# A change to a kernel

A Trainium2 kernel in raw Bass. Each change is traced through the code before it is run; then its result is given, and at the end why.

## The inputs

From the reference program:

~~~python
D_MODEL = 1024
BATCH = 1
SEQ = 256
DEPTH = 2
N_MIXERS = 2
N_HEADS = 8
HEAD_DIM = D_MODEL // N_HEADS
DIFF_HALF = HEAD_DIM // 2
MOBA_BLOCK = 256
MOBA_TOPK = 3
Q_BLOCK = 128
D_FF = -(-8 * D_MODEL // (3 * 256)) * 256
N_BUCKETS = 32
MAX_EXACT = N_BUCKETS // 2
MAX_DISTANCE = 2048
N_MOBA_LAYERS = (DEPTH + 1) // 2
N_DIFF_LAYERS = DEPTH // 2
RMS_EPS = 1e-6
NEG_INF = -1e30
DEPTH_2 = 1
N_MIXERS_2 = 3
CONF_CONV_WIDTH = 31
POOL_WINDOWS = (2, 4, 8, 16)
POOL_GROUPS = len(POOL_WINDOWS)
POOL_GROUP_DIM = D_MODEL // POOL_GROUPS
SHORT_CONV_WIDTH = 3
FFN_CONV_WIDTH = 3
D_FF_2 = 2816
LN_EPS = 1e-5
N_A = (DEPTH_2 + N_MIXERS_2 - 1) // N_MIXERS_2
N_B = (DEPTH_2 + N_MIXERS_2 - 2) // N_MIXERS_2
N_C = (DEPTH_2 + N_MIXERS_2 - 3) // N_MIXERS_2
_drawn_inputs = setup_inputs
def setup_inputs(seed=0):
    out = dict(first_inputs(seed))
    for name, value in second_inputs(seed + 1).items():
        if name != "x":
            out[name + "_2"] = value
    return out
def setup_inputs(seed=0):
    import zlib
    import numpy as np
    out = dict(_drawn_inputs(seed))
    spreads = {}
    factors = {'mod_b_2': 2.814,
     'norm_pre_mix_2': 5.671,
     'norm_post_mix_2': 6.04,
     'norm_pre_ffn_2': 4.676,
     'norm_post_ffn_2': 6.213,
     'a_pw1_b_2': 8.0,
     'a_dw_b_2': 7.641,
     'a_ln_g_2': 5.156,
     'a_ln_b_2': 8.0,
     'a_pw2_b_2': 8.0,
     'f_dw_b_2': 8.0}
    for name, (base, spread) in spreads.items():
        noise = np.random.default_rng([zlib.crc32(name.encode()), seed]).standard_normal(out[name].shape)
        drawn = base * np.exp(spread * noise) if base else spread * noise
        out[name] = __import__('jax').numpy.asarray(drawn.astype(out[name].dtype))
    for name, factor in factors.items():
        out[name] = (out[name] * factor).astype(out[name].dtype)
    return out
~~~

## The kernel

This version passes the check below. Parts that the changes do not touch are left out, as marked.

~~~python
from contextlib import ExitStack
import concourse.bass as bass
from concourse import mybir
F32 = mybir.dt.float32
F32R = mybir.dt.float32r
ALU = mybir.AluOpType
ACT = mybir.ActivationFunctionType
AX = mybir.AxisListType
P = 128
S = 256
D = 1024
H = 8
KT = D // P
TT = S // P
FT = 22
FF = FT * P
CONV = 31
NP = 13
EPS, LN_EPS = 1e-6, 1e-5
LAMBDA_INIT = 0.8 - 0.6 * 0.7408182206817179
REL = 384
BLK = 512
NBLK = 6 * D // BLK
PADW = S + CONV - 1
LAST = 5
NORM, PW1B, DWB, LNG, LNB, SUB = 0, 48, 64, 72, 80, 88
FDW, ADW = 89, 89 + 8 * FT
COLS = ADW + CONV * KT
PAR_ROWS = (16, 89, 4 * FT, 4 * FT, 16 * KT, 15 * KT)
USE = {0: (0, 0, 0, 0), 1: (4, 4, 4, 4), 2: (15, 15, 15, 4), 3: (19, 19, 19, 8),
       4: (30, 30, 30, 8), 5: (34, 34, 32, 10)}
ROWS = {0: 0, 1: 8, 2: 30, 3: 38, 5: 60}
STEPS = {1: 0, 3: 22, 4: 44, 5: 52}
HEADS = {0: 0, 2: 8}
GATE_BANK = {0: 1, 1: 2, 2: 2, 3: 2, 4: 2, 5: 2}
NI_A, NI_F, NI_C = H // 2, FT // 2, KT // 2
def build(nc, x, c, rel_bias, ada_w, ada_b, norm_g, moba_w_qkv, moba_w_o, diff_w_qkv, diff_w_o,
          diff_lambda, diff_subln_g, ffn_w_in, ffn_w_out, c_2, mod_w_2, mod_b_2, norm_pre_mix_2,
          norm_post_mix_2, norm_pre_ffn_2, norm_post_ffn_2, a_pw1_w_2, a_pw1_b_2, a_dw_w_2, a_dw_b_2,
          a_ln_g_2, a_ln_b_2, a_pw2_w_2, a_pw2_b_2, f_up_w_2, f_dw_w_2, f_dw_b_2, f_down_w_2,
          bucket_onehot, causal_fill, out):
    with ExitStack() as ctx:
        def sb(name, shape, dt=F32):
            return ctx.enter_context(nc.sbuf_tensor(name, shape, dt))
        def sem(name):
            return ctx.enter_context(nc.semaphore(name))
        rel_rows = nc.dram_tensor("rel_rows", (H, P, REL), F32, kind="Internal").ap()
        raw = sb("raw", [P, 8, D])
        whi = sb("whi", [P, 8, D], F32R)
        wlo = sb("wlo", [P, 8, D], F32R)
        ada_raw = sb("ada_raw", [P, 4, 2, BLK])
        acc = sb("acc", [P, 6 * D])
        xt_eps = sb("xt", [P, TT, D + 1])
        xs_pad = sb("xs", [P, TT, D + 1])
        h_hi = sb("h_hi", [P, KT, S], F32R)
        h_lo = sb("h_lo", [P, KT, S], F32R)
        head_bias = sb("head_bias", [P, H, REL])
        Ga = sb("Ga", [P, D])
        Gf = sb("Gf", [P, D])
        ab_hi = sb("ab_hi", [P, 2, PADW], F32R)
        ab_lo = sb("ab_lo", [P, 2, PADW], F32R)
        mix = sb("mix", [P, 2688])
        cols = sb("cols", [P, COLS])
        csil = sb("csil", [P, 16])
        colA = sb("colA", [P, KT])
        colB = sb("colB", [P, KT])
        taps = sb("taps", [P, 2, 72])
        ident = sb("ident", [P, P])
        ones = sb("ones", [P, P])
        small = sb("small", [P, 96])
        relt = sb("relt", [32, H])
        Y = ctx.enter_context(nc.psum_tensor("Y", [P, 4, 512], F32))
        work = ctx.enter_context(nc.psum_tensor("work", [P, 4, 512], F32))
        xt, xs = xt_eps[:, :, 0:D], xs_pad[:, :, 0:D]
        a_hi, a_lo = ab_hi[:, :, 0:S], ab_lo[:, :, 0:S]
        u_hi, u_lo = ab_hi, ab_lo
        qk = mix[:, 0:512]
        vv = mix[:, 512:1024].rearrange("p (t n) -> p t n", t=TT)
        pr = mix[:, 1024:1792].rearrange("p (c n) -> p c n", c=2)
# ... lines 80 to 101 left out
        par_bank = [Y[:, 3, :], work[:, 0, :], work[:, 1, :], work[:, 2, :], Y[:, 1, :], Y[:, 2, :]]
        mod_bank = {s: Y[:, 3, :] if s == 0 else work[:, 0, :] for s in range(6)}
        ssx, rsx = small[:, 0:2], small[:, 4:6]
        ssy, msy, rsy = small[:, 6:8], small[:, 8:10], small[:, 10:12]
        mhalf, eps2 = small[:, 12:13], small[:, 13:14]
        mmax, mneg = small[:, 14:18], small[:, 18:22]
        msum, mrec = small[:, 22:26], small[:, 26:30]
        lrec = small[:, 30:32]
        sso, mso, rso = small[:, 32:34], small[:, 34:36], small[:, 36:38]
        subg = small[:, 38:39]
        lamv, lame, lamf = small[:, 40:42], small[:, 42:44], small[:, 44:46]
        lneps, ln_ms, ln_rs = small[:, 48:49], small[:, 50:52], small[:, 52:54]
        ld = [sem(f"unit_loaded{u}") for u in range(8)]
        hi = [sem(f"unit_hi{u}") for u in range(8)]
        lo = [sem(f"unit_lo{u}") for u in range(8)]
        used = [sem(f"unit_multiplied{u}") for u in range(8)]
        ada_ld = [sem(f"ada_loaded{k}") for k in range(4)]
        gemv = sem("gemv_steps")
        acc_zero, acc_bias = sem("acc_zero"), [sem(f"acc_bias{n}") for n in range(1, 7)]
        c_loaded, par_loaded, x_loaded = sem("c_loaded"), sem("par_loaded"), sem("x_loaded")
        rel_loaded, rel_mm, rel_row = sem("rel_loaded"), sem("rel_mm"), sem("rel_row")
        rel_stored, bias_loaded = sem("rel_stored"), sem("bias_loaded")
        lam_loaded, lam_seq, lam_exp = sem("lam_loaded"), sem("lam_seq"), sem("lam_exp")
        b2_loaded, gain_loaded = sem("b2_loaded"), sem("gain_loaded")
        id_zero, consts = sem("id_zero"), sem("consts")
        par_T, cols_ready, csil_ready = sem("par_T"), sem("cols_ready"), sem("csil_ready")
        ssx_done, rsx_done = sem("ssx_done"), sem("rsx_done")
        ssy_done, msy_done, rsy_done = sem("ssy_done"), sem("msy_done"), sem("rsy_done")
        xs_ready = sem("xs_ready")
        hT, h32v, h32a, hhi, hlo = sem("hT"), sem("h32v"), sem("h32a"), sem("h_hi_done"), sem("h_lo_done")
        x_ready, y0_done, y_tmp = sem("x_ready"), sem("y0_done"), sem("y_tmp")
        mod_cols, mod_cols_used = sem("mod_cols"), sem("mod_cols_used")
        mod_ga, mod_gf = sem("mod_ga"), sem("mod_gf")
        mod_ga_used, mod_gf_used = sem("mod_ga_used"), sem("mod_gf_used")
# ... lines 136 to 154 left out
        block = ctx.enter_context(nc.Block())
        def need(eng, s, v):
            if not (isinstance(v, int) and v <= 0):
                eng.wait_ge(s, v)
        def sweep(eng, peel, n, s, body):
            for i in range(peel):
                body(i, True)
            end = n - 1 if s == LAST else n
            if end - peel > 1:
                with eng.Fori(peel, end) as i:
                    body(i, True)
            elif end > peel:
                body(peel, True)
            if s == LAST:
                body(n - 1, False)
# ... lines 170 to 176 left out
        def _(sp):
            def load(u, n, src):
                need(sp, hi[u], n)
                need(sp, lo[u], n)
                dst = raw[:, u, :]
                if len(src.shape) == 3:
                    dst = dst.rearrange("p (k n) -> p k n", k=KT)
                sp.dma_start(dst, src).then_inc(ld[u], 16)
            def col_unit(w, at):
                return w[:, bass.ds(at, P)].rearrange("(k p) n -> p k n", p=P)
            def row_unit(w, at):
                return w[bass.ds(at, P), :]
            def unit(s, p, i, j):
                at = i * (2 * P) + j * P
                if s in (0, 2):
                    src = col_unit(qkv_w[s][0], at + p * D) if p < 3 else row_unit(o_w[s][0], at)
                elif s == 4:
                    src = col_unit(a_pw1_w_2[0], at + p * D)
                else:
                    src = col_unit(in_w[s], at + p * FF) if p < 2 else row_unit(out_w[s], at)
                load(2 * p + j, i + USE[s][p], src)
            def pw2_pair(r, p, n):
                for j in range(2):
                    load(2 * p + j, n, row_unit(a_pw2_w_2[0], (2 * r + j) * P))
            def ada_quarters(layer, b, ks):
                m8 = (b + NBLK * layer) * 8
                for k in ks:
                    need(sp, gemv, m8 + (2 * k - 6))
                    sp.dma_start(ada_raw[:, k, :, :],
                                 ada[layer][k * 2 * P:(k + 1) * 2 * P, bass.ds(b * BLK, BLK)]
                                 .rearrange("(k p) n -> p k n", p=P)).then_inc(ada_ld[k], 16)
            def ada_block(layer, b):
                ada_quarters(layer, b, range(4))
            def units(s, slots, i, j):
                for p in slots:
                    unit(s, p, i, j)
            ada_block(0, 0)
            ada_block(0, 1)
            units(0, (0,), 0, 0)
            units(0, (1,), 0, 0)
            ada_block(0, 2)
            ada_block(0, 3)
            units(0, (0, 1, 2), 0, 1)
            units(0, (2,), 0, 0)
            for s in range(LAST + 1):
                more = s < LAST
                if s in (0, 2):
                    def attention_loads(i, j):
                        if isinstance(i, int) and i == NI_A:
                            if more:
                                units(s + 1, (0, 1), 0, j)
                            unit(s, 3, i - 1, j)
                            if more:
                                unit(s + 1, 2, 0, j)
                        else:
                            units(s, (0, 1), i, j)
                            unit(s, 3, i - 1, j)
                            unit(s, 2, i, j)
                        if s == 0 and not (isinstance(i, int) and i == 1):
                            ada_block(0, i * 2 + j)
                    attention_loads(1, 0)
                    attention_loads(1, 1)
                    with sp.Fori(2, NI_A) as i:
                        attention_loads(i, 0)
                        attention_loads(i, 1)
                    attention_loads(NI_A, 0)
                    attention_loads(NI_A, 1)
                elif s == 4:
                    with sp.Fori(1, NI_C) as i:
                        units(4, (0, 1), i, 0)
                        units(4, (0, 1), i, 1)
                    if more:
                        units(5, (0, 1), 0, 0)
                        units(5, (0, 1), 0, 1)
                    pw2_pair(2, 2, USE[4][2] + 1)
                    pw2_pair(3, 3, USE[4][3] + 1)
                    if more:
                        units(5, (2,), 0, 0)
                        units(5, (2,), 0, 1)
                else:
                    def ffn_loads(i, j):
                        if s == 5:
                            if isinstance(i, int) and i <= 4:
                                ada_quarters(2, NBLK - 2 + (i - 1) // 2, ((i - 1) % 2 * 2 + j,))
                        elif isinstance(i, int) and i <= 2:
                            ada_quarters(s // 2, NBLK - 3 + i, (2 * j, 2 * j + 1))
                        else:
# ... lines 264 to 286 left out
            for t in range(TT):
                sp.wait_ge(x_ready, 2 * LAST + t + 1)
                sp.dma_start(out[0, t * P:(t + 1) * P, :], xt[:, t, :]).then_inc(stored, 16)
            sp.wait_ge(stored, 16 * TT)
        @block.gpsimd
        def _(pool):
            def row(src):
                return bass.AP(src.tensor, src.offset, [[0, P], [1, D]])
            def acc_init(n, layer, lo_c, hi_c):
                pool.memset(acc[:, lo_c:hi_c], 0.0).then_inc(acc_zero, 1)
                pool.wait_ge(acc_zero, n)
                bias = ada_b[layer:layer + 1, lo_c:hi_c] if layer < 2 else mod_b_2[0:1, lo_c:hi_c]
                pool.dma_start(acc[0:1, lo_c:hi_c], bias).then_inc(acc_bias[n - 1], 16)
            def gains(layer):
                need(pool, x_ready, 4 * layer)
                post = ((norm_g[layer, 1], norm_g[layer, 3]) if layer < 2
                        else (norm_post_mix_2[0], norm_post_ffn_2[0]))
                for g, src in zip((Ga, Gf), post):
                    pool.dma_start(g[:], row(src)).then_inc(gain_loaded, 16)
                if layer == 2:
                    pool.dma_start(b2row, a_pw2_b_2[0:1, :]).then_inc(b2_loaded, 16)
            def rstd(ss, ms, rs, ss_done, ms_done, rs_done, at, t):
                pool.wait_ge(ss_done, at + 1)
                pool.tensor_scalar(ms[:, t:t + 1], ss[:, t:t + 1], EPS, None, ALU.add).then_inc(ms_done, 1)
                pool.wait_ge(ms_done, at + 1)
                pool.tensor_tensor(rs[:, t:t + 1], ms[:, t:t + 1], mhalf, ALU.pow).then_inc(rs_done, 1)
# ... lines 313 to 315 left out
            pool.affine_select(out=ident[:], in_=ident[:], compare_op=ALU.not_equal, fill=1.0, base=0,
                               pattern=[[-1, P]], channel_multiplier=1).then_inc(consts, 1)
            pool.memset(ones[:], 1.0).then_inc(consts, 1)
            pool.memset(mhalf, -0.5).then_inc(consts, 1)
            pool.memset(eps2, 2 * EPS).then_inc(consts, 1)
# ... lines 321 to 324 left out
            for s in range(LAST + 1):
# ... lines 326 to 330 left out
                elif s < 5:
                    pool.wait_ge(mod_ga, s // 2 + 1)
                    pool.wait_ge(mod_cols, s + 1)
                    acc_init(s + 2, s // 2 + 1, 0, 5 * D)
                if s == 0:
                    pool.wait_ge(rel_row, 1)
                    pool.wait_ge(ada_ld[3], 4 * 16)
                    pool.dma_start(rel_rows, relrow.unsqueeze(1).broadcast_to([H, P, REL])).then_inc(rel_stored, 16)
                    pool.wait_ge(rel_stored, 16)
# ... lines 340 to 343 left out
                if s == 2:
                    def head_rstd(i):
                        for at in range(2 * TT):
                            t = at % TT
                            pool.wait_ge(oss, i * 4 + at + 1)
                            pool.tensor_tensor(mso[:, t:t + 1], sso[:, t:t + 1], eps2, ALU.add).then_inc(oms, 1)
                            pool.wait_ge(oms, i * 4 + at + 1)
                            pool.tensor_tensor(rso[:, t:t + 1], mso[:, t:t + 1], mhalf, ALU.pow)\
                                .then_inc(ors, 1)
# ... lines 353 to 363 left out
        def _(pe):
            def col_product(dst, u, n, early=None, before=None):
                pe.wait_ge(lo[u], n + 1)
                for k in range(KT):
                    if early is not None and k % 2 == 0:
                        pe.wait_ge(hlo, 4 * early + k // 2 + 1)
                    ws = slice(k * P, (k + 1) * P)
                    for m, (w, h) in enumerate(((whi, h_hi), (whi, h_lo), (wlo, h_hi))):
                        mm = pe.matmul(dst, w[:, u, ws], h[:, k, :], start=(k == 0 and m == 0),
                                       stop=(k == KT - 1 and m == 2))
                        if before is not None and k == 0 and m == 0:
                            mm.then_inc(before, 1)
                mm.then_inc(used[u], 1)
            def row_product(a_h, a_l, u, n, first=False, end=False):
                pe.wait_ge(lo[u], n + 1)
                for t in range(TT):
                    ts = slice(t * P, (t + 1) * P)
                    for m, (a, w) in enumerate(((a_h, whi), (a_h, wlo), (a_l, whi))):
                        for f in range(2):
                            mm = pe.matmul(Y[:, 2 * t + f, :], a[:, ts], w[:, u, f * 512:(f + 1) * 512],
                                           start=(first and m == 0), stop=(end and m == 2))
                    if t == 0 and end:
                        mm.then_inc(y0_done, 1)
                mm.then_inc(used[u], 1)
            def mod_columns(s, layer, b0):
                for b in range(b0, b0 + 2 * D // BLK):
                    pe.wait_ge(gemv, 8 * (NBLK * layer + b + 1))
                    for n in range(BLK // P):
                        m, at = (b - b0) * (BLK // P) + n, b * BLK + n * P
                        mm = pe.matmul(mod_bank[s][:, m:m + 1], acc[:, at:at + P], ones[:, 0:1], start=True, stop=True)
                mm.then_inc(mod_cols, 1)
            def mod_first(layer):
                mod_columns(2 * layer, layer, 0)
            def mod_gate(base, bank, done):
                for f in range(2):
                    mm = pe.matmul(work[:, bank + f, :], ones[:], acc[:, base + f * BLK:base + (f + 1) * BLK],
                                   start=True, stop=True)
                mm.then_inc(done, 1)
            def mod_gate_a(layer):
                pe.wait_ge(gemv, 8 * (NBLK * layer + 6))
                mod_gate(2 * D, GATE_BANK[2 * layer], mod_ga)
            def mod_next(layer):
                mod_columns(2 * layer + 1, layer, 3 * D // BLK)
            def mod_gate_f(layer):
                pe.wait_ge(gemv, 8 * NBLK * (layer + 1))
                mod_gate(5 * D, GATE_BANK[2 * layer + 1], mod_gf)
            def pre_norm(s):
                if s == 0:
                    pe.wait_ge(cols_ready, len(PAR_ROWS) - 1)
                else:
                    pe.wait_ge(mod_cols_used, s + 1)
                if s % 2:
                    pe.wait_ge(mod_ga_used, s // 2 + 1)
                for t in range(TT):
                    pe.wait_ge(xs_ready, 2 * s + t + 1)
                    for k in range(KT):
                        at = (k % 2) * S + t * P
                        mm = pe.transpose(work[:, k // 2, at:at + P], xs[:, t, k * P:(k + 1) * P], ident[:])
                        if t == TT - 1 and k % 2:
                            mm.then_inc(hT, 1)
            pe.wait_ge(consts, 6)
            for g, rows in enumerate(PAR_ROWS):
                if g == 0:
                    pe.wait_ge(c_loaded, 32)
                elif g == 1:
                    pe.wait_ge(par_loaded, 16 * 16)
                pe.transpose(par_bank[g][:, 0:rows], prow[0:rows, g, :],
                             ident[0:rows, 0:rows]).then_inc(par_T, 1)
            pe.wait_ge(rel_loaded, 48)
            pe.matmul(Y[0:H, 0, 0:REL], relt[:], onehot, start=True, stop=True).then_inc(rel_mm, 1)
            def attention(s):
                hb, rb, nb, nb3 = HEADS[s], ROWS[s], USE[s][0], USE[s][3]
                def head_out_T(T, n):
                    pe.wait_ge(osn, (T - hb) * 2 + 2)
                    pe.wait_ge(v_ev, n)
                    for t in range(TT):
                        mm = pe.transpose(work[:, 1, S + t * P:S + (t + 1) * P], osc[:, t * P:(t + 1) * P], ident[:])
                    mm.then_inc(oT_mm, 1)
                def probs_T(T, more=True):
                    pe.wait_ge(p_done, T * 2 + 2)
                    pe.wait_ge(q_ev, (T + 2 if more else T + 1))
                    for m in range(3):
                        mm = pe.transpose(work[:, 0, m * P:(m + 1) * P], pr[:, 0, m * P:(m + 1) * P], ident[:])
                    mm.then_inc(pT_mm, 1)
                def head_values(i, j):
                    pe.wait_ge(pT_ev, i * 2 + (hb + j + 1))
                    pe.wait_ge(v_ev, i + (hb // 2 + 1))
                    if s == 2:
                        need(pe, alo, i * 2 + (rb + j))
                    v0, v1 = (vv[:, t, j * P:(j + 1) * P] for t in range(TT))
                    if s == 0:
                        pe.matmul(work[:, 3, 0:P], v0, pT[:, 0:P], start=True, stop=True)
                        pe.matmul(work[:, 3, P:S], v0, pT[:, P:S], start=True, stop=False)
                        mm = pe.matmul(work[:, 3, P:S], v1, pT[:, S:3 * P], start=False, stop=True)
# ... lines 458 to 477 left out
                def values(T, n):
# ... lines 479 to 490 left out
                    mm.then_inc(used[5], 1)
                def w_o(i, j, first=False, end=False):
                    pe.wait_ge(alo, i * 2 + (rb + j + 1))
                    row_product(a_hi[:, j, :], a_lo[:, j, :], 6 + j, i + nb3, first, end)
                def step(i, j):
                    T = i * 2 + (hb + j)
# ... lines 497 to 524 left out
                T = hb + H
# ... lines 526 to 539 left out
            def gated(s):
                rb, fb, nb, nb2 = ROWS[s], STEPS[s], USE[s][0], USE[s][2]
                def down(i, j, first=False, end=False):
                    pe.wait_ge(alo, i * 2 + (rb + j + 1))
                    row_product(a_hi[:, j, :], a_lo[:, j, :], 4 + j, i + nb2, first, end)
# ... lines 545 to 563 left out
                def both(i, more):
                    step(i, 0)
                    step(i, 1)
# ... lines 567 to 572 left out
            def conformer():
                nb, fb = USE[4][0], STEPS[4]
                def conv(i, j):
                    T = i * 2 + j
                    pe.wait_ge(ulo, T + 1)
                    need(pe, conv_done, T - 1)
                    for m in range(NP):
                        pe.wait_ge(diag_done, T * NP + (m + 1))
                        for n, (w, u) in enumerate(((0, u_hi), (0, u_lo), (1, u_hi))):
                            mm = pe.matmul(Y[:, j, 0:S], diag[w][:, m, :], u[:, j, m:m + S],
                                           start=(m == 0 and n == 0), stop=(m == NP - 1 and n == 2))
                        mm.then_inc(diag_used, 1)
                def mean_sum(t, first=False, end=False):
                    pe.wait_ge(conv_done, t + 1)
                    mm = pe.matmul(Y[:, 2, 0:S], ones[:], convT[:, bass.ds(t, 1), :].rearrange("p a n -> p (a n)"),
                                   start=first, stop=end)
                    if end:
                        mm.then_inc(mean_mm, 1)
# ... lines 591 to 605 left out
                def both(i, more):
                    step(i, 0)
                    step(i, 1)
# ... lines 609 to 613 left out
                for t in range(TT):
                    for k in range(2):
                        at = k * S + t * P
                        mm = pe.matmul(Y[:, 3, t:t + 1], xs[:, 0, at:at + P], ones[:, 0:1],
                                       start=(k == 0), stop=(k == 1))
                mm.then_inc(var_mm, 1)
                pe.wait_ge(ln_dg, TT)
                for t in range(TT):
                    mm = pe.matmul(work[:, 1, t * P:(t + 1) * P], ones[:], ln_diag[:, t, :], start=True, stop=True)
                mm.then_inc(lrs_mm, 1)
                mod_gate_a(2)
                pe.wait_ge(b2_loaded, 16)
                pe.wait_ge(lms_done, 1)
                for t in range(TT):
                    for f in range(2):
                        pe.matmul(Y[:, 2 * t + f, :], ones[0:1, :], b2row[:, f * 512:(f + 1) * 512],
                                  start=True, stop=False)
                for k in range(KT):
                    r, j = k // 2, k % 2
                    pe.wait_ge(p_lo, r + 1)
                    row_product(h_hi[:, k, :], h_lo[:, k, :], 4 + 2 * (r % 2) + j,
                                USE[4][2 + r % 2] + r // 2, end=(k == KT - 1))
                mod_next(2)
            for s in range(LAST + 1):
                pre_norm(s)
                if s == 0:
                    pe.wait_ge(csil_ready, 1)
                    mod_first(0)
                if s:
                    pe.wait_ge(x_ready, 2 * s)
                else:
                    pe.wait_ge(rel_row, 1)
                if s in (0, 2):
                    attention(s)
                elif s == 4:
                    conformer()
                else:
                    gated(s)
        @block.scalar
        def _(act):
            def prep(u, n):
                act.wait_ge(ld[u], n * 16 + 16)
                need(act, used[u], n)
                act.activation(whi[:, u, :], raw[:, u, :], ACT.Copy).then_inc(hi[u], 1)
            def pre_stats(s):
                if s == 0:
                    act.wait_ge(consts, 6)
                for t in range(TT):
                    if s == 0:
                        act.wait_ge(x_loaded, 32)
                    else:
                        act.wait_ge(x_ready, 2 * (s - 1) + t + 1)
                    act.activation(xs_pad[:, t, :], xt_eps[:, t, :], ACT.Square, scale=D ** -0.5,
                                   accum_out=ssx[:, t:t + 1]).then_inc(ssx_done, 1)
            def params(dst, src, s):
                act.dma_start(dst, src).then_inc(s, 16)
            def rows(src):
                return src.rearrange("a (r p) -> (a r) p", p=P)
# ... lines 672 to 675 left out
            act.wait_ge(par_T, 1)
            act.activation(csil[:], par_bank[0][:, 0:16], ACT.Silu).then_inc(csil_ready, 1)
            pre = [norm_g[0, 0:1], norm_g[0, 2:3], norm_g[1, 0:1], norm_g[1, 2:3], norm_pre_mix_2,
                   norm_pre_ffn_2, a_pw1_b_2, a_dw_b_2, a_ln_g_2, a_ln_b_2, diff_subln_g]
# ... lines 680 to 705 left out
            def pre_norm(s):
                if s:
                    pre_stats(s)
                act.wait_ge(mod_cols_used, s + 1)
                def scaled(b):
                    act.wait_ge(hT, 4 * s + b + 1)
                    for k in (2 * b, 2 * b + 1):
                        bank = work[:, b, (k % 2) * S:(k % 2 + 1) * S]
                        a = act.activation(bank, bank, ACT.Identity, scale=colA[:, k:k + 1],
                                           bias=colB[:, k:k + 1])
                    a.then_inc(h32a, 1)
                def high(b):
                    act.wait_ge((h32v, h32a)[b % 2], 2 * s + b // 2 + 1)
                    act.activation(h_hi[:, 2 * b:2 * b + 2, :].rearrange("p k n -> p (k n)"), work[:, b, :],
                                   ACT.Copy).then_inc(hhi, 1)
                scaled(1)
                high(0)
                high(1)
                scaled(3)
                high(2)
                high(3)
            def post_norm(s, u, n):
                for t in range(TT):
                    if t == 0:
                        act.wait_ge(y0_done, s + 1)
                    else:
                        act.wait_ge(used[u], n + 1)
                    act.activation(xs[:, t, :], Y[:, 2 * t:2 * t + 2, :].rearrange("p a b -> p (a b)"),
                                   ACT.Square, scale=D ** -0.5,
                                   accum_out=ssy[:, t:t + 1]).then_inc(ssy_done, 1)
            def attention(s):
                hb, rb, nb, nb3 = HEADS[s], ROWS[s], USE[s][0], USE[s][3]
                ne = 2 if s == 0 else 4
                def probs_T(T):
                    act.wait_ge(pT_mm, T + 1)
                    need(act, pv_mm, T)
                    act.activation(pT, work[:, 0, 0:3 * P], ACT.Copy).then_inc(pT_ev, 1)
                def out_hi(i, j):
                    if s == 0:
                        act.wait_ge(pv_mm, i * 2 + (hb + j + 1))
                        src, by = work[:, 3, 0:S], 1.0
                    else:
                        act.wait_ge(oT_mm, i * 2 + (j + 1))
                        src, by = work[:, 1, S:2 * S], subg
                    need(act, used[6 + j], i + nb3)
                    act.activation(a_hi[:, j, :], src, ACT.Copy, scale=by).then_inc(ahi, 1)
                def squares(T):
                    act.wait_ge(ocp, T - hb + 1)
                    for t in range(TT):
                        need(act, oT_mm, T - hb)
                        act.activation(osc[:, t * P:(t + 1) * P], oraw[:, t * P:(t + 1) * P], ACT.Square,
                                       scale=0.125, accum_out=sso[:, t:t + 1]).then_inc(oss, 1)
                def step(i, j, more):
                    T = i * 2 + (hb + j)
# ... lines 760 to 793 left out
                def both(i, more):
                    step(i, 0, more)
                    step(i, 1, more)
# ... lines 797 to 801 left out
                T = hb + H
# ... lines 803 to 808 left out
            def gated(s):
                rb, fb, nb, nb2 = ROWS[s], STEPS[s], USE[s][0], USE[s][2]
                gate = gate_of[s]
                def step(i, j, more):
                    start = isinstance(i, int) and i == 0
                    F = i * 2 + (fb + j)
# ... lines 815 to 836 left out
                def both(i, more):
                    step(i, 0, more)
                    step(i, 1, more)
                sweep(act, 1, NI_F, s, both)
            def conformer():
# ... lines 842 to 848 left out
                def step(i, j, more):
                    start = isinstance(i, int) and i == 0
                    T = i * 2 + j
                    F = T + fb
# ... lines 853 to 872 left out
                def both(i, more):
                    step(i, 0, more)
                    step(i, 1, more)
# ... lines 876 to 898 left out
            for s in range(LAST + 1):
# ... lines 900 to 906 left out
                if s in (0, 2):
                    attention(s)
                    post_norm(s, 7, USE[s][3] + NI_A - 1)
                elif s == 4:
                    conformer()
                    post_norm(s, 7, USE[4][3] + 1)
                else:
                    gated(s)
                    post_norm(s, 5, USE[s][2] + NI_F - 1)
        @block.vector
        def _(dve):
            def prep(u, n):
                dve.wait_ge(hi[u], n + 1)
                dve.tensor_tensor(wlo[:, u, :], raw[:, u, :], whi[:, u, :].bitcast(F32),
                                  ALU.subtract).then_inc(lo[u], 1)
            def gemv_step(layer, b, q):
                k, m = q // 2, b + NBLK * layer
                if q % 2 == 0:
                    dve.wait_ge(ada_ld[k], m * 16 + 16)
                if q:
                    dve.wait_ge(gemv, m * 8 + q)
                at = acc[:, bass.ds(b * BLK, BLK)]
                ccol = (8 if layer == 2 else 0) + q
                dve.scalar_tensor_tensor(at, ada_raw[:, k, q % 2, :], csil[:, ccol:ccol + 1], at,
                                         ALU.mult, ALU.add).then_inc(gemv, 1)
            def gemv_start(n):
                dve.wait_ge(acc_bias[n - 1], 16)
            def columns(s):
                dve.wait_ge(mod_cols, s + 1)
                dve.wait_ge(cols_ready, len(PAR_ROWS) - 1)
                dve.scalar_tensor_tensor(colA[:], mod_bank[s][:, KT:2 * KT], 1.0,
                                         cols[:, NORM + KT * s:NORM + KT * (s + 1)], ALU.add, ALU.mult)
                dve.tensor_copy(colB[:], mod_bank[s][:, 0:KT]).then_inc(mod_cols_used, 1)
            def pre_norm(s):
                if s:
                    for t in range(TT):
                        dve.wait_ge(rsx_done, 2 * s + t + 1)
                        dve.tensor_scalar(xs[:, t, :], xt[:, t, :], rsx[:, t:t + 1], None,
                                          ALU.mult).then_inc(xs_ready, 1)
                dve.wait_ge(mod_cols_used, s + 1)
                for b in (0, 2):
                    dve.wait_ge(hT, 4 * s + b + 1)
                    for k in (2 * b, 2 * b + 1):
                        bank = work[:, b, (k % 2) * S:(k % 2 + 1) * S]
                        v = dve.tensor_scalar(bank, bank, colA[:, k:k + 1], colB[:, k:k + 1], ALU.mult, ALU.add)
                    v.then_inc(h32v, 1)
                for b in range(4):
                    dve.wait_ge(hhi, 4 * s + b + 1)
                    hs = slice(2 * b, 2 * b + 2)
                    dve.tensor_tensor(h_lo[:, hs, :].rearrange("p k n -> p (k n)"), work[:, b, :],
                                      h_hi[:, hs, :].rearrange("p k n -> p (k n)").bitcast(F32),
                                      ALU.subtract).then_inc(hlo, 1)
            gemv_start(1)
            dve.wait_ge(csil_ready, 1)
            for b in range(4):
                for q in range(KT):
                    gemv_step(0, b, q)
                if b == 2:
                    dve.wait_ge(rel_mm, 1)
                    dve.tensor_tensor(relrow, Y[0:H, 0, 0:REL], relrow, ALU.add).then_inc(rel_row, 1)
                if b > 1:
                    prep(2 * b - 4, 0)
            def gate_a(s):
                dve.wait_ge(mod_ga, s // 2 + 1)
                dve.wait_ge(gain_loaded, 32 * (s // 2 + 1))
                b = GATE_BANK[s]
                dve.tensor_tensor(Ga[:], work[:, b:b + 2, :].rearrange("p a b -> p (a b)"), Ga[:],
                                  ALU.mult).then_inc(mod_ga_used, 1)
            def gate_f(s):
                dve.wait_ge(mod_gf, s // 2 + 1)
                b = GATE_BANK[s]
                dve.tensor_tensor(Gf[:], work[:, b:b + 2, :].rearrange("p a b -> p (a b)"), Gf[:],
                                  ALU.mult).then_inc(mod_gf_used, 1)
            def post_norm(s):
                G, G_used = (Ga, mod_ga_used) if s % 2 == 0 else (Gf, mod_gf_used)
                dve.wait_ge(G_used, s // 2 + 1)
                for t in range(TT):
# ... lines 984 to 990 left out
                    dve.scalar_tensor_tensor(xt[:, t, :], yG[:, t, :], rsy[:, t:t + 1], xt[:, t, :], ALU.mult,
                                             ALU.add).then_inc(x_ready, 1)
            def attention(s):
                hb, rb, nb, nb3 = HEADS[s], ROWS[s], USE[s][0], USE[s][3]
                def out_lo(i, j):
                    R = i * 2 + (rb + j)
                    dve.wait_ge(ahi, R + 1)
                    high = a_hi[:, j, :].bitcast(F32)
                    if s == 0:
                        dve.tensor_tensor(a_lo[:, j, :], work[:, 3, 0:S], high, ALU.subtract).then_inc(alo, 1)
                    else:
                        dve.scalar_tensor_tensor(a_lo[:, j, :], work[:, 1, S:2 * S], subg, high, ALU.mult,
                                                 ALU.subtract).then_inc(alo, 1)
                def copy_out(T):
                    dve.wait_ge(pv_mm, T + 1)
                    dve.tensor_copy(oraw, work[:, 1, 0:S]).then_inc(ocp, 1)
                def norm_out(T):
                    for t in range(TT):
                        dve.wait_ge(ors, (T - hb) * 2 + (t + 1))
                        dve.wait_ge(ocp, T - hb + 1)
                        dve.tensor_scalar(osc[:, t * P:(t + 1) * P], oraw[:, t * P:(t + 1) * P],
                                          rso[:, t:t + 1], None, ALU.mult).then_inc(osn, 1)
                def softmax(T, h, between):
# ... lines 1014 to 1017 left out
                    for g in range(ng):
                        dve.scalar_tensor_tensor(pr[:, g, :], work[:, 2 + g, 0:3 * P], scale_of[s],
                                                 head_bias[:, bass.ds(h, 1), :].rearrange("p a n -> p (a n)"),
                                                 ALU.mult, ALU.add).then_inc(sb_done, 1)
                    dve.wait_ge(sb_done, n1 + ng)
                    for q, (a, b) in enumerate(((0, P), (P, 3 * P))):
# ... lines 1024 to 1049 left out
                def step(i, j, more):
                    T = i * 2 + (hb + j)
                    start = isinstance(i, int) and i == 0
                    first = start and j == 0
                    def sums(q0, q1):
                        if s == 0 and not start:
                            for q in range(q0, q1):
                                gemv_step(0, i * 2 + (2 + j), q)
                        elif s == 2 and first:
                            for q in range(q0, q1):
                                gemv_step(1, NBLK - 3, q)
# ... lines 1061 to 1064 left out
                    def between():
                        if s == 2 and not first:
                            copy_out(T - 1)
                        elif s == 0 and j:
                            out_lo(i, 0)
                        elif s == 0 and not first:
                            out_lo(i - 1, 1)
                        if more:
                            prep(j, i + (nb + 1))
                            prep(2 + j, i + (nb + 1))
# ... lines 1075 to 1081 left out
                def both(i, more):
                    step(i, 0, more)
                    step(i, 1, more)
                sweep(dve, 1, NI_A, s, both)
                T = hb + H
# ... lines 1087 to 1093 left out
            def lam_and_gain():
# ... lines 1095 to 1098 left out
                dve.wait_ge(lam_seq, 1)
                dve.tensor_reduce(lamv, lam_pr.rearrange("p (a n) -> p a n", a=2), AX.X, ALU.add).then_inc(lam_seq, 1)
                dve.wait_ge(lam_exp, 1)
                dve.tensor_tensor(lamf[:, 1:2], lame[:, 0:1], lame[:, 1:2], ALU.subtract).then_inc(lam_seq, 1)
                dve.wait_ge(lam_seq, 3)
                dve.tensor_scalar(lamf[:, 0:1], lamf[:, 1:2], LAMBDA_INIT, None, ALU.add).then_inc(lam_seq, 1)
                dve.tensor_scalar(subg, cols[:, SUB:SUB + 1], (1.0 - LAMBDA_INIT) * 2 ** 0.5, None, ALU.mult).then_inc(lam_seq, 1)
                dve.wait_ge(lam_seq, 5)
            def gated(s):
# ... lines 1108 to 1110 left out
                def step(i, j, more):
                    start = isinstance(i, int) and i == 0
                    t1 = i * 2 + (j + 1)
                    F = i * 2 + (fb + j)
                    def sums(q):
                        if s == 5:
                            if isinstance(i, int) and i < 4 and q % 2 == 0:
                                gemv_step(2, NBLK - 2 + i // 2, i % 2 * 4 + 2 * j + q // 2)
                        elif isinstance(i, int) and i < 2:
                            gemv_step(s // 2, NBLK - 2 + i, 4 * j + q)
                        else:
                            gemv_step(s // 2 + 1, i - 2, 4 * j + q)
# ... lines 1123 to 1130 left out
                    if s == 5:
# ... lines 1132 to 1135 left out
                        dve.scalar_tensor_tensor(gt[:, 1:S], g[:, 0:S - 1], taps[:, j, 2:3], gt[:, 1:S],
                                                 ALU.mult, ALU.add).then_inc(cv_seq, 1)
                        if more:
                            prep(j, i + (nb + 1))
                        n = i * 6 + 3 * j
                        dve.wait_ge(cv_seq, n + 1)
                        dve.scalar_tensor_tensor(gt[:, 2:S], g[:, 0:S - 2], taps[:, j, 0:1], gt[:, 2:S],
                                                 ALU.mult, ALU.add).then_inc(cv_g, 1)
                        dve.wait_ge(used[2 + j], i + (nb + 1))
                        dve.tensor_scalar(ut, u[:, 0:S], taps[:, j, 5:6], taps[:, j, 7:8], ALU.mult,
                                          ALU.add).then_inc(cv_seq, 1)
                        dve.wait_ge(cv_seq, n + 2)
                        dve.scalar_tensor_tensor(ut[:, 1:S], u[:, 0:S - 1], taps[:, j, 3:4], ut[:, 1:S],
                                                 ALU.mult, ALU.add).then_inc(cv_seq, 1)
                        dve.wait_ge(cv_seq, n + 3)
                        dve.scalar_tensor_tensor(ut[:, 2:S], u[:, 0:S - 2], taps[:, j, 1:2], ut[:, 2:S],
                                                 ALU.mult, ALU.add).then_inc(cv_u, 1)
                        dve.wait_ge(cv_u, t1)
                        dve.wait_ge(gate_done, F + 1)
# ... lines 1155 to 1174 left out
                def both(i, more):
                    if isinstance(i, int) and i == 1 and s < 5:
                        gemv_start(s + 2)
                    step(i, 0, more)
                    step(i, 1, more)
# ... lines 1180 to 1182 left out
            def conformer():
# ... lines 1184 to 1192 left out
                def combine(i, j):
                    T = i * 2 + j
                    dve.wait_ge(diag_used, T * NP + NP)
                    dve.wait_ge(part_done, T + 1)
                    dve.tensor_tensor(convT[:, bass.ds(T, 1), :].rearrange("p a n -> p (a n)"),
                                      Y[:, j, 0:S], part[:, j, :], ALU.add).then_inc(conv_done, 1)
                def step(i, j, more):
                    start = isinstance(i, int) and i == 0
                    T = i * 2 + j
                    F = T + fb
# ... lines 1203 to 1214 left out
                    dve.scalar_tensor_tensor(u[:, CONV - 1:PADW], work[:, 2 * j, 0:S], taps[:, j, 31:32],
                                             gate[:, j, :], ALU.add, ALU.mult).then_inc(act_done, 1)
                    if more:
                        prep(2 + j, i + (nb + 1))
# ... lines 1219 to 1237 left out
                    dve.wait_ge(tap_seq, n + (CONV - NP))
                    dve.tensor_tensor(part[:, j, :], cacc[:, 0, :], cacc[:, 1, :], ALU.add).then_inc(part_done, 1)
                def both(i, more):
                    step(i, 0, more)
                    step(i, 1, more)
# ... lines 1243 to 1249 left out
                dve.wait_ge(sq_done, 2)
                dve.tensor_tensor(xs[:, 0, :], xs[:, 0, :], xs[:, 1, :], ALU.add).then_inc(fold_done, 1)
                dve.wait_ge(fold_done, 1)
                dve.tensor_tensor(xs[:, 0, 0:2 * S], xs[:, 0, 0:2 * S], xs[:, 0, 2 * S:4 * S],
                                  ALU.add).then_inc(fold_done, 1)
                dve.wait_ge(lrs_done, 1)
                for t in range(TT):
# ... lines 1257 to 1265 left out
                    dve.wait_ge(p_hi, r + 1)
                    dve.tensor_tensor(h_lo[:, hs, :], convT[:, hs, :], h_hi[:, hs, :].bitcast(F32),
                                      ALU.subtract).then_inc(p_lo, 1)
                    if r < 2:
                        prep(6 + r, USE[4][3])
                gate_a(4)
                for p in (2, 3):
                    for j in range(2):
                        prep(2 * p + j, USE[4][p] + 1)
                for q in range(KT):
                    gemv_step(2, NBLK - 3, q)
            for s in range(LAST + 1):
                columns(s)
                pre_norm(s)
                if s == 0:
                    prep(1, 0)
                    prep(3, 0)
                if s in (0, 2, 4, 5):
                    for j in range(2):
                        prep(4 + j, USE[s][2])
                if s in (0, 2):
                    if s == 0:
                        dve.wait_ge(bias_loaded, 32)
                        gemv_start(2)
                    else:
                        lam_and_gain()
                    attention(s)
                    post_norm(s)
                elif s == 4:
                    conformer()
                    post_norm(s)
                else:
# ... lines 1298 to 1312 left out
_INS = ["x", "c", "rel_bias", "ada_w", "ada_b", "norm_g", "moba_w_qkv", "moba_w_o", "diff_w_qkv",
# ... lines 1314 to 1317 left out
def kernel(**inputs):
# ... lines 1319 to 1325 left out
    for name, a in given.items():
        arrays[f"in_{name}"] = a
        args.append(nc.dram_tensor(f"in_{name}", a.shape, mybir.dt.from_np(a.dtype), kind="ExternalInput").ap())
    out = nc.dram_tensor("out", (1, S, D), F32, kind="ExternalOutput").ap()
# ... lines 1330 to 1333 left out
~~~

## The check

Each version is built for the chip and then run in the instruction-level simulator with its race detector on. The run must end, and the outputs must be finite and agree with the reference within bounds. A version can fail by a data race, a semaphore race, a deadlock, NaN or inf, wrong values, a read of memory that it has not written, or a refusal by the build. The simulator fills memory that was never written with NaN and refuses most reads of bytes that still belong to an earlier tile.

## Change 1, to the kernel above

~~~diff
--- before.py
+++ after.py
@@ -21,6 +21,7 @@
 REL = 384
 BLK = 512
 NBLK = 6 * D // BLK
+FIRST = 2 * D // BLK
 PADW = S + CONV - 1
 LAST = 5
 NORM, PW1B, DWB, LNG, LNB, SUB = 0, 48, 64, 72, 80, 88
@@ -61,6 +62,7 @@
         ab_lo = sb("ab_lo", [P, 2, PADW], F32R)
         mix = sb("mix", [P, 2688])
         cols = sb("cols", [P, COLS])
+        mod_half = sb("mod_half", [P, 2 * KT])
         csil = sb("csil", [P, 16])
         colA = sb("colA", [P, KT])
         colB = sb("colB", [P, KT])
@@ -116,7 +118,7 @@
         lo = [sem(f"unit_lo{u}") for u in range(8)]
         used = [sem(f"unit_multiplied{u}") for u in range(8)]
         ada_ld = [sem(f"ada_loaded{k}") for k in range(4)]
-        gemv = sem("gemv_steps")
+        gemv, first_mm, halves = sem("gemv_steps"), sem("first_quarters_multiplied"), sem("mod_halves")
         acc_zero, acc_bias = sem("acc_zero"), [sem(f"acc_bias{n}") for n in range(1, 7)]
         c_loaded, par_loaded, x_loaded = sem("c_loaded"), sem("par_loaded"), sem("x_loaded")
         rel_loaded, rel_mm, rel_row = sem("rel_loaded"), sem("rel_mm"), sem("rel_row")
@@ -200,8 +202,14 @@
                     load(2 * p + j, n, row_unit(a_pw2_w_2[0], (2 * r + j) * P))
             def ada_quarters(layer, b, ks):
                 m8 = (b + NBLK * layer) * 8
+                first = layer == 0 and isinstance(b, int) and b < FIRST
                 for k in ks:
-                    need(sp, gemv, m8 + (2 * k - 6))
+                    if first and k < 2:
+                        need(sp, first_mm, b)
+                    elif first:
+                        need(sp, gemv, m8 + (4 * k - 12))
+                    else:
+                        need(sp, gemv, m8 + (2 * k - 6))
                     sp.dma_start(ada_raw[:, k, :, :],
                                  ada[layer][k * 2 * P:(k + 1) * 2 * P, bass.ds(b * BLK, BLK)]
                                  .rearrange("(k p) n -> p k n", p=P)).then_inc(ada_ld[k], 16)
@@ -210,12 +218,9 @@
             def units(s, slots, i, j):
                 for p in slots:
                     unit(s, p, i, j)
-            ada_block(0, 0)
-            ada_block(0, 1)
-            units(0, (0,), 0, 0)
-            units(0, (1,), 0, 0)
-            ada_block(0, 2)
-            ada_block(0, 3)
+            for b in range(FIRST):
+                ada_block(0, b)
+            units(0, (0, 1), 0, 0)
             units(0, (0, 1, 2), 0, 1)
             units(0, (2,), 0, 0)
             for s in range(LAST + 1):
@@ -234,6 +239,8 @@
                             unit(s, 2, i, j)
                         if s == 0 and not (isinstance(i, int) and i == 1):
                             ada_block(0, i * 2 + j)
+                    if s == 0:
+                        sp.wait_ge(first_mm, FIRST)
                     attention_loads(1, 0)
                     attention_loads(1, 1)
                     with sp.Fori(2, NI_A) as i:
@@ -421,6 +428,21 @@
                         mm = pe.transpose(work[:, k // 2, at:at + P], xs[:, t, k * P:(k + 1) * P], ident[:])
                         if t == TT - 1 and k % 2:
                             mm.then_inc(hT, 1)
+            def first_columns(b):
+                pe.wait_ge(ada_ld[0], 16 * (b + 1))
+                pe.wait_ge(ada_ld[1], 16 * (b + 1))
+                for n in range(BLK // P):
+                    m = b * (BLK // P) + n
+                    for q in range(KT // 2):
+                        mm = pe.matmul(mod_bank[0][:, m:m + 1], ada_raw[:, q // 2, q % 2, n * P:(n + 1) * P],
+                                       csil[:, q:q + 1], start=(q == 0), stop=(q == KT // 2 - 1))
+                mm.then_inc(first_mm, 1)
+                pe.wait_ge(gemv, 8 * (b + 1))
+                for n in range(BLK // P):
+                    m, at = 2 * KT + b * (BLK // P) + n, b * BLK + n * P
+                    mm = pe.matmul(mod_bank[0][:, m:m + 1], acc[:, at:at + P], ones[:, 0:1], start=True, stop=True)
+                if b == FIRST - 1:
+                    mm.then_inc(mod_cols, 1)
             pe.wait_ge(consts, 6)
             for g, rows in enumerate(PAR_ROWS):
                 if g == 0:
@@ -429,6 +451,10 @@
                     pe.wait_ge(par_loaded, 16 * 16)
                 pe.transpose(par_bank[g][:, 0:rows], prow[0:rows, g, :],
                              ident[0:rows, 0:rows]).then_inc(par_T, 1)
+                if g == 0:
+                    pe.wait_ge(csil_ready, 1)
+                    first_columns(0)
+                    first_columns(1)
             pe.wait_ge(rel_loaded, 48)
             pe.matmul(Y[0:H, 0, 0:REL], relt[:], onehot, start=True, stop=True).then_inc(rel_mm, 1)
             def attention(s):
@@ -635,10 +661,11 @@
                                 USE[4][2 + r % 2] + r // 2, end=(k == KT - 1))
                 mod_next(2)
             for s in range(LAST + 1):
+                if s == 0:
+                    first_columns(2)
                 pre_norm(s)
                 if s == 0:
-                    pe.wait_ge(csil_ready, 1)
-                    mod_first(0)
+                    first_columns(3)
                 if s:
                     pe.wait_ge(x_ready, 2 * s)
                 else:
@@ -923,20 +950,30 @@
                 k, m = q // 2, b + NBLK * layer
                 if q % 2 == 0:
                     dve.wait_ge(ada_ld[k], m * 16 + 16)
-                if q:
-                    dve.wait_ge(gemv, m * 8 + q)
+                first = layer == 0 and isinstance(b, int) and b < FIRST
+                if q != (4 if first else 0):
+                    dve.wait_ge(gemv, m * 8 + (2 * (q - 4) if first else q))
                 at = acc[:, bass.ds(b * BLK, BLK)]
                 ccol = (8 if layer == 2 else 0) + q
                 dve.scalar_tensor_tensor(at, ada_raw[:, k, q % 2, :], csil[:, ccol:ccol + 1], at,
-                                         ALU.mult, ALU.add).then_inc(gemv, 1)
+                                         ALU.mult, ALU.add).then_inc(gemv, 2 if first else 1)
             def gemv_start(n):
                 dve.wait_ge(acc_bias[n - 1], 16)
             def columns(s):
                 dve.wait_ge(mod_cols, s + 1)
                 dve.wait_ge(cols_ready, len(PAR_ROWS) - 1)
-                dve.scalar_tensor_tensor(colA[:], mod_bank[s][:, KT:2 * KT], 1.0,
+                if s == 0:
+                    dve.tensor_copy(mod_half[:], mod_bank[0][:, 0:2 * KT]).then_inc(halves, 1)
+                    dve.wait_ge(halves, 1)
+                    dve.tensor_tensor(mod_half[:], mod_half[:], mod_bank[0][:, 2 * KT:4 * KT],
+                                      ALU.add).then_inc(halves, 1)
+                    dve.wait_ge(halves, 2)
+                    mod = mod_half
+                else:
+                    mod = mod_bank[s]
+                dve.scalar_tensor_tensor(colA[:], mod[:, KT:2 * KT], 1.0,
                                          cols[:, NORM + KT * s:NORM + KT * (s + 1)], ALU.add, ALU.mult)
-                dve.tensor_copy(colB[:], mod_bank[s][:, 0:KT]).then_inc(mod_cols_used, 1)
+                dve.tensor_copy(colB[:], mod[:, 0:KT]).then_inc(mod_cols_used, 1)
             def pre_norm(s):
                 if s:
                     for t in range(TT):
@@ -958,14 +995,13 @@
                                       ALU.subtract).then_inc(hlo, 1)
             gemv_start(1)
             dve.wait_ge(csil_ready, 1)
-            for b in range(4):
-                for q in range(KT):
+            for b in range(FIRST):
+                for q in range(KT // 2, KT):
                     gemv_step(0, b, q)
                 if b == 2:
                     dve.wait_ge(rel_mm, 1)
                     dve.tensor_tensor(relrow, Y[0:H, 0, 0:REL], relrow, ALU.add).then_inc(rel_row, 1)
-                if b > 1:
-                    prep(2 * b - 4, 0)
+            prep(0, 0)
             def gate_a(s):
                 dve.wait_ge(mod_ga, s // 2 + 1)
                 dve.wait_ge(gain_loaded, 32 * (s // 2 + 1))
@@ -1278,8 +1314,8 @@
                 columns(s)
                 pre_norm(s)
                 if s == 0:
-                    prep(1, 0)
-                    prep(3, 0)
+                    for u in (2, 1, 3):
+                        prep(u, 0)
                 if s in (0, 2, 4, 5):
                     for j in range(2):
                         prep(4 + j, USE[s][2])
~~~

### Trace

1. Hunks in order.
- Constant `FIRST = 2 * D // BLK` = 2048 // 512 = 4.
- SBUF tensor `mod_half` [128, 16] F32, 64 bytes a partition.
- Semaphores `first_mm` and `halves`.
- `ada_quarters`: for layer 0, b < 4, quarters 0 and 1 of `ada_raw` are gated by `first_mm`, quarters 2 and 3 by `gemv`.
- SP start: four ada blocks come first, then units in slots 0, 2, then 1, 3, 5, then 4.
- SP: `sp.wait_ge(first_mm, FIRST)` before the attention loads of s = 0.
- PE: `first_columns(b)` writes `mod_bank[0]` = `Y[:, 3, :]`, columns 0..31, and increments `first_mm` and finally `mod_cols`.
- PE: calls for b = 0, 1 after parameter transpose 0; b = 2 before `pre_norm(0)`; b = 3 after it.
- DVE `gemv_step`: steps 4..7 only for the first blocks, +2 each.
- DVE `columns(0)`: adds the two halves through `mod_half`.
- DVE start: preps reordered to 0, then 2, 1, 3 after `pre_norm(0)`.

2. SBUF space. raw, whi, wlo 98304; ada_raw 16384 gives 114688; acc 24576 gives 139264; xt and xs 16400 give 155664; h_hi and h_lo 16384 give 172048; head_bias 12288 gives 184336; Ga and Gf 8192 give 192528; ab 4576 gives 197104; mix 10752 gives 207856; cols 513 × 4 = 2052 gives 209908. The new 64 gives 209972; csil, colA, colB 128 give 210100; taps 576, ident and ones 1024, small 384, relt 32 give 212116. The Trainium skill's SBUF page gives about 208 KiB usable. About 700 bytes remain before padding; lines 80 to 101 are left out, but a 64-byte addition fits beside what is printed.

3. `gemv` arithmetic. In block 0, q = 4 has no gemv wait, q = 5 waits 2, q = 6 waits 4, q = 7 waits 6, and each adds 2, so the block ends at 8. Block 3 starts at 24, waits 26, 28, 30 and ends at 32. Block 4 has a symbolic b, so `first` is false: q = 1 waits 33 and each step adds 1. All totals 8(b+1) are kept, so later waits keep their meaning. DVE is the only incrementer and each step waits for the one before; q = 4 of the next block touches other `acc` columns.

4. Is `then_inc(gemv, 2 ...)` legal on a compute engine? The Trainium skill's overview says compute semaphores increment by 1, beside the rule that DMA increments by 16. The printed call takes a value argument, and whether the builder rejects 2 is not shown. This remains the one open legality question; it cannot be closed by a printed line.

5. Reuse of `ada_raw`. b = 0 issues all four quarters with no wait (0, 0, -4, 0). b = 1: quarters 0, 1 wait `first_mm` 1; quarter 2 waits gemv 8 + 8 - 12 = 4, after steps 4 and 5, its readers; quarter 3 waits 8, after steps 6 and 7. b = 3: `first_mm` 3, gemv 20 and 24. Could the increment come before all reads in `first_columns`? It sits on the last of 16 matmuls, and the tensor engine page states that MATMULs complete in program order, so it covers them.
For block 4 the old formula gives 26, 28, 30, 32. Quarter 0 at 26 would no longer prove its reader done, since PE reads it. The added `sp.wait_ge(first_mm, FIRST)` stands before any such load and closes this. Quarter 2 needs 28 and waits 30; quarter 3 needs 32 and waits 32.

6. Are two DMAs ever in flight on one `ada_ld[k]`? For k = 0, 1 the next issue follows `first_mm`, which PE raises only after `pe.wait_ge(ada_ld[0], 16 * (b + 1))` and the same on `ada_ld[1]`. For k = 2, 3 DVE waits the full count before its steps. DVE's later wait of 80 on `ada_ld[0]` for block 4 is consistent, because each quarter was still loaded four times.

7. Cycle at the start. PE waits `par_T`'s consumer ACT through `csil_ready` 1, which needs only transpose 0. `first_columns(0)` waits ada loads and gemv 8; DVE needs `acc_bias[0]`, csil, and quarters 2 and 3, all issued without waits. `first_columns(1)` needs SP's b = 1 loads, freed by `first_mm` 1 and gemv 4, 8. PE then goes on to the other transposes and `rel_mm`. DVE finishes gemv block 2 (24) before `dve.wait_ge(rel_mm, 1)`. That block's quarters 2 and 3 wait gemv 12 and 16, but SP first waits `first_mm` 2, raised in `first_columns(1)`, before `rel_mm`. No cycle.

8. b = 3 on SP waits `first_mm` 3, from `first_columns(2)`, which stands after `rel_mm` on PE. The unit loads now come after that. If ACT performs prep 0 before its parameter copies, does PE depend on it? PE needs `par_loaded` and `rel_loaded` before `first_columns(2)`. Lines 680 to 705 (and 321 to 324 of pool) are left out, so the place of ACT's prep against its DMA issues is not visible; the printed edges show no loop. `pre_norm(0)` comes only after `first_columns(2)`, so its `cols_ready` and `xs_ready` waits do not hold back the loads.
`first_mm` 4 needs `pre_norm(0)` on PE. SP by then has already issued units 0, 2, 1, 3, 5, 4 with n = 0, no waits, so ACT's preps can run before it. DVE's preps wait `hi`, ACT's wait `ld` only at n = 0, hence order 0, 2, 1, 3 against ACT's order forms no cycle. `columns(0)` waits `mod_cols` 1, raised after `pre_norm(0)`, which needs nothing from DVE columns.

9. PSUM bank 3 of Y. ACT reads columns 0..15 for csil; PE writes there only after `pe.wait_ge(csil_ready, 1)`. The other parameter banks are work 0, 1, 2 and Y 1, 2; rel uses Y 0. DVE reads Y 3 only after `mod_cols` 1, and PE's next work on Y 3 in attention follows `alo`, which DVE raises later. No collision.
Does a `start=True` spoil another group? The PSUM page says it clears bits over the whole bank, not data. For each m the four q matmuls run consecutively and finish before the next start, so no open sum loses its bits.

10. Values. Columns 0..15 hold the sum over q = 0..3 of `ada_raw` slices times `csil[:, q]`; columns 16..31 hold the partition sum of `acc`, with q = 4..7 and the bias row. `m` ends at 3·4+3 = 15 and 31. Their sum is the old column. Operands are F32 SBUF with a [128, 1] moving operand, as with `ones[:, 0:1]`; `ones` is covered by `consts` 6.

11. `columns(0)`. The copy writes `mod_half` and adds `halves` 1; the add waits 1 and reads one PSUM and one SBUF operand, which keeps the page's limit of one PSUM tensor input; `halves` 2 precedes colA and colB. In-place add uses the identical pattern. The Vector page's warning on same-engine read-after-write is met by these waits.

12. Pool's reset of `acc` waits `mod_cols`, printed as s + 1 for the visible branch; for s = 1 that is 2, and the increment is on the last matmul of `mod_next(0)`, which follows every earlier read of `acc` blocks 0..3 on PE. The s = 0 branch is partly left out.

13. The removed `mod_first(0)` held the gemv waits 8..32; `first_columns` has the same per block. The riskiest access is the block-4 load into quarters 0 and 1, closed by `sp.wait_ge(first_mm, FIRST)`. Remaining doubt lies in the increment of 2 and the unseen ACT start. The forecast is a pass.

Verdict before the run: it passes the check (chance of passing: 82 in 100).

### Result

The version passed the check.

## Why change 1 passed

A near version deadlocked:

~~~text
DeadlockException: Deadlock detected!
simulate(): machine quiescent with 15 timeline(s) still parked — deadlock:
  The program has branches, so an instruction said to be still to come may never run.
  Core 0: SP is stuck at I-257 (DMACopy, kernel.py:213): first_quarters_multiplied (Sem137) is 4 and must be >= 8. Everything found on this core that adds to it has run; PE I-1382 (Matmult, kernel.py:437) is the last in program order.
  Core 0: DVE is stuck at I-8115 (FusedRegOps, just before 
~~~

From that version to this one:

~~~diff
--- before.py
+++ after.py
@@ -203,5 +203,5 @@
             def ada_quarters(layer, b, ks):
                 m8 = (b + NBLK * layer) * 8
-                first = layer == 0 and isinstance(b, int)
+                first = layer == 0 and isinstance(b, int) and b < FIRST
                 for k in ks:
                     if first and k < 2:
@@ -951,5 +951,5 @@
                 if q % 2 == 0:
                     dve.wait_ge(ada_ld[k], m * 16 + 16)
-                first = layer == 0 and isinstance(b, int)
+                first = layer == 0 and isinstance(b, int) and b < FIRST
                 if q != (4 if first else 0):
                     dve.wait_ge(gemv, m * 8 + (2 * (q - 4) if first else q))
~~~

The easiest place to break is the choice between the split path and the old one. Python integers for `b` do not stop at block 3. On SP, `attention_loads(NI_A, j)` with `NI_A` = 4 reaches `ada_block(0, i * 2 + j)` as literal blocks 8 and 9, and `ffn_loads` for s = 1 gives 10 and 11. On DVE, `gemv_step(s // 2, NBLK - 2 + i, ...)` also gives literal 10 and 11. Only `b < FIRST` keeps these on the old `gemv` waits and +1 steps.

The near version lacks that bound. Its block 8 takes `need(sp, first_mm, b)`, a wait for 8, while `first_columns` runs for b = 0 to 3 and raises `first_mm` to 4. The message shows exactly this: `first_quarters_multiplied` is 4 and must be >= 8, with every increment done. DVE is likely parked behind the missing load; its line is cut off. The wrong +2 counts in DVE blocks 10 and 11 were not run there.

The deciding rule is in the code: a semaphore wait needs enough increments. For block 4, whose `b` is symbolic, quarters 0 and 1 are protected separately by `sp.wait_ge(first_mm, FIRST)`.

On a chip. No chip run of this version is shown, and a pass in the simulator leaves that open.

The trace in hindsight. The forecast was right. Steps 3 and 5 decided most of it: the +2 steps keep each block at 8(b+1), and the added wait for `first_mm` 4 guards quarters 0 and 1 before block 4. The gap is in steps 3 and 5: they stop at block 4, symbolic, and never try the literal blocks 8 to 11, where `b < FIRST` does the work. The pass settles the doubt of step 4 about an increment of 2 for builder and simulator only, and that of step 8 about ACT's unseen start order. Steps 2, 8, 9 and 12 rested partly on left-out lines.

To carry over. When a special protocol covers only the first blocks and is selected by `isinstance(b, int)`, list every literal call on each engine, peeled last trips and later phases included, and compare the wait with the number of increments that exist.
